# A change to a kernel

A Trainium2 kernel in Tile for eight cores. Each change is traced through the code before it is run; then its result is given, and at the end why.

## The inputs

From the reference program:

~~~python
D_MODEL = 2048
BATCH = 1
SEQ = 256
DEPTH = 2
GRID_W = 64
CTX_LEN = 256
N_MIXERS = 2
N_ATTN_LAYERS = (DEPTH + N_MIXERS - 1) // N_MIXERS
N_FOURIER_LAYERS = DEPTH // N_MIXERS
HEAD_DIM = 64
VALUE_DIM = 2 * HEAD_DIM
N_HEADS = D_MODEL // VALUE_DIM
Q_WIDTH = N_HEADS * 2 * HEAD_DIM
ATTN_WIDTH = N_HEADS * VALUE_DIM
ATTN_SCALE = HEAD_DIM ** -0.5
Q_BLOCK = 128
ROPE_THETA = 10000.0
ROPE_FREQS = HEAD_DIM // 4
FOURIER_GROUPS = 8
FOURIER_WIDTH = D_MODEL
FOURIER_GROUP_DIM = FOURIER_WIDTH // FOURIER_GROUPS
FFN_HIDDEN = ((8 * D_MODEL // 3 + 255) // 256) * 256
RMS_EPS = 1e-6
kernel_name = 'hybrid_diffattn_fnet_dit_trunk'
_drawn_inputs = setup_float32
def setup_float32(seed: int = 0) -> dict:
    key = jax.random.key(0)
    ks = jax.random.split(key, 16)
    nrm = jax.random.normal
    D = D_MODEL
    return {
        'x': nrm(ks[0], (BATCH, SEQ, D), jnp.float32),
        'c': nrm(ks[1], (BATCH, D), jnp.float32),
        'ctx': nrm(ks[2], (BATCH, CTX_LEN, D), jnp.float32),
        'c_ctx': nrm(ks[3], (D,), jnp.float32),
        'mod_w': nrm(ks[4], (DEPTH, D, 6 * D), jnp.float32) * (0.5 * D ** -0.5),
        'mod_b': 0.01 * nrm(ks[5], (DEPTH, 6 * D), jnp.float32),
        'norm_g': 1.0 + 0.05 * nrm(ks[6], (DEPTH, 4, D), jnp.float32),
        'ffn_w_gu': nrm(ks[7], (DEPTH, D, 2 * FFN_HIDDEN), jnp.float32) * D ** -0.5,
        'ffn_w_down': nrm(ks[8], (DEPTH, FFN_HIDDEN, D), jnp.float32) * FFN_HIDDEN ** -0.5,
        'attn_w_qkv': nrm(ks[9], (N_ATTN_LAYERS, D, 2 * Q_WIDTH + ATTN_WIDTH), jnp.float32) * D ** -0.5,
        'attn_w_o': nrm(ks[10], (N_ATTN_LAYERS, ATTN_WIDTH, D), jnp.float32) * ATTN_WIDTH ** -0.5,
        'attn_lambda': 0.1 * nrm(ks[11], (N_ATTN_LAYERS, 4, HEAD_DIM), jnp.float32),
        'attn_subln_g': 1.0 + 0.05 * nrm(ks[12], (N_ATTN_LAYERS, VALUE_DIM), jnp.float32),
        'four_w_in': nrm(ks[13], (N_FOURIER_LAYERS, D, FOURIER_WIDTH), jnp.float32) * D ** -0.5,
        'four_w_out': nrm(ks[14], (N_FOURIER_LAYERS, FOURIER_WIDTH, D), jnp.float32) * FOURIER_WIDTH ** -0.5,
    }
def setup_float32(seed=0):
    import zlib
    import numpy as np
    out = dict(_drawn_inputs(seed))
    spreads = {}
    factors = {}
    for name, (base, spread) in spreads.items():
        noise = np.random.default_rng([zlib.crc32(name.encode()), seed]).standard_normal(out[name].shape)
        drawn = base * np.exp(spread * noise) if base else spread * noise
        out[name] = __import__('jax').numpy.asarray(drawn.astype(out[name].dtype))
    for name, factor in factors.items():
        out[name] = (out[name] * factor).astype(out[name].dtype)
    return out
def setup_inputs():
    return {k: jnp.asarray(v).astype(jnp.bfloat16) for k, v in setup_float32(0).items()}
~~~

## The kernel

This version passes the check below. Parts that the changes do not touch are left out, as marked.

~~~python
import math
from contextlib import ExitStack
import numpy as np
import ml_dtypes
from concourse import mybir
import concourse.bass as bass
D = 2048
EPS = 1e-6
GROUPS = [list(range(8))]
def input_shard_spec():
    c = ("core_a", "core_b", "hbm")
    return {
        "norm_g": (None, None, c),
# ... lines 14 to 18 left out
def _tables():
    bf = ml_dtypes.bfloat16
# ... lines 21 to 27 left out
    rope = np.stack([np.cos(ang), np.sin(ang)], 1).astype(np.float32)
# ... lines 29 to 41 left out
    cs = np.concatenate([np.cos(th), np.sin(th), -np.sin(th)], 1) / 16
    dft = cs.reshape(2, 128, 768).transpose(1, 0, 2).copy().astype(bf)
    return consts, rope, dft, sel
def kernel(tc, ins, outs):
    nc = tc.nc
    bf = mybir.dt.bfloat16
# ... lines 48 to 50 left out
    AX = mybir.AxisListType
    ET = mybir.EngineType
    out = outs[0]
    SQD = math.sqrt(D)
# ... lines 55 to 57 left out
    rope_d = nc.inline_tensor(rope_np, name="k_rope")
    dft_d = nc.inline_tensor(dft_np, name="k_dft")
    sel_d = nc.inline_tensor(sel_np, name="k_sel")
    pid = nc.sync.partition_id()
    pida = nc.scalar.partition_id()
    def gate(inst, on):
        if on is not None:
            tc.add_manual_dep(
                inst.ins,
                on.ins.name,
                mybir.DependencyInfo(mybir.DependencyClass.Sync, mybir.DependencyReason.DATA),
                reason="order",
            )
    with ExitStack() as es:
        wp = es.enter_context(tc.sbuf_pool(name="w", bufs=7))
        cp = es.enter_context(tc.sbuf_pool(name="c", bufs=1))
        wk = es.enter_context(tc.sbuf_pool(name="wk", bufs=2))
        ap_ = es.enter_context(tc.sbuf_pool(name="act", bufs=1))
        pm = es.enter_context(tc.psum_pool(name="pm", bufs=8))
# ... lines 77 to 80 left out
        def load(t, src, on=None, eng=None):
            i = (eng or nc.sync).dma_start(out=t, in_=src)
            gate(i, on)
            if eng is None:
                if len(inflight) >= 4:
                    gate(i, inflight[-4])
                inflight.append(i)
            return i
        def dyn(src, c, s, lo, n):
            return src.rearrange("(k p) (s c) -> p k s c", p=128, c=c)[:, :, s, bass.ds(pid * (c // 8) + lo, n)]
        def load_k(w, src, on=None, parts=4):
            n = 16 // parts
            return [load(w[:, i * n : i * n + n], src[:, i * n : i * n + n], on) for i in range(parts)]
        def pe_tr(dst, src):
            nc.tensor.transpose(dst, src, ident)
        HB = [ap_.tile([128, 2, 8, 256], bf, name=f"hb{j}") for j in range(3)]
        hall = [HB[m // 2][:, m % 2] for m in range(6)]
        zbuf = ap_.tile([128, 2, 8, 256], bf, name="zbuf")
        sta = cp.tile([128, 4, 2, 8, 4], f32, name="sta")
# ... lines 100 to 102 left out
        cc = es.enter_context(tc.collective(
            replica_groups=GROUPS,
            shared_outs=[b[:] for b in HB] + [zbuf[:], sta[:], mm_[:], rmsall[:]], sems=50))
        nsent = [0]
        def send(dst, src, on=None):
            sem = cc.sems[nsent[0]]
            nsent[0] += 1
            inc = cc.remote_dma_broadcast_einops(dst, src, remote_sem=sem, repeat="R p f -> S p R f")
            gate(cc.last_trigger, on)
            cc.wait_inc(sem, inc, acquire=[dst])
        xin = wk.tile([128, 1024], bf, name="xin", tag="k2", bufs=4)
        dummy = cp.tile([1, 2], f32, name="dummy")
        nc.vector.memset(dummy[:], 0.0)
        nc.scalar.activation(dummy[:, 0:1], dummy[:, 1:2], ACT.Square)
        for w, nm, eng, pd in ((0, "x", None, pid), (1, "ctx", nc.scalar, pida)):
            for hf in range(2):
                load(xin[64 * hf + 32 * w : 64 * hf + 32 * w + 32, :],
                     ins[nm][0, bass.ds(pd * 32, 32), 1024 * hf : 1024 * hf + 1024], eng=eng)
        modw = {}
        def load_mod(i, s, on=None, parts=4):
            modw[i, s] = wtile()
            return load_k(modw[i, s], dyn(ins["mod_w"][i], 2048, s, 0, 256), on, parts)
        load_mod(0, 1)
        load_mod(0, 0)
        cst = cp.tile([128, 384], bf, name="cst")
        selt = cp.tile([128, 128], f32, name="selt")
        load(selt[:], sel_d[:, :], eng=nc.scalar)
        load(cst[:], consts_d[:, :], eng=nc.scalar)
# ... lines 131 to 139 stand in the diff
        ss = cp.tile([128, 2], f32, name="ss")
# ... lines 141 to 150 stand in the diff
        sse = cp.tile([128, 1], f32, name="sse")
        nc.vector.tensor_scalar(sse[:], ssp[:], D * EPS, None, ALU.add)
        r0 = cp.tile([128, 1], f32, name="r0")
        nc.gpsimd.tensor_tensor(r0[:], sse[:], mhalf[:, 0:1], ALU.pow)
        xs = wk.tile([128, 1024], bf, name="xs", tag="k2", bufs=4)
# ... lines 156 to 161 stand in the diff
        nc.scalar.activation(cth[:], vt_ps[:, 0:32], ACT.Tanh, scale=0.5)
        nc.vector.tensor_scalar(cth[:], cth[:], 0.5, 0.5, ALU.mult, ALU.add)
        cT = cp.tile([128, 32], bf, name="cT")
        nc.vector.tensor_tensor(cT[:], cth[:], vt_ps[:, 0:32], ALU.mult)
        vt = cp.tile([128, 41], f32, name="vt")
        nc.vector.tensor_copy(vt[:], vt_ps[:, 32:73])
        def g_own(i, n):
# ... lines 169 to 177 stand in the diff
        nc.scalar.activation(xpay[1][:], tpv[:, 1], ACT.Copy)
        def mod_thunks(i, s):
            ps = pm.tile([128, 2, 2], f32, name="mod_ps", tag="ps")
            w = modw[i, s]
            def mm(q, k):
                nc.tensor.matmul(ps[:, q, :], lhsT=w[:, k, 128 * q : 128 * q + 128], rhs=cT[:, k::16],
# ... lines 184 to 190 left out
        def mod_scale(dst, i, s, gi, j=0, ps=None):
            ps = ps if ps is not None else mod_mm(i, s)
            t = cp.tile([128, 2], f32, name=f"ms{i}{s}{j}")
            nc.vector.scalar_tensor_tensor(t[:], ps[:, :, j], 1.0, b_own(i, s), ALU.add, ALU.add)
            nc.vector.scalar_tensor_tensor(dst, t[:], SQD, g_own(i, gi), ALU.mult, ALU.mult)
            return ps
        def mod_shift(dst, i, s, ps=None):
            ps = ps if ps is not None else mod_mm(i, s)
            return ps, nc.vector.tensor_tensor(dst, ps[:, :, 0], b_own(i, s), ALU.add)
        def mod_gate(i, s, gi, ps=None):
# ... lines 201 to 203 left out
            nc.vector.tensor_tensor(t[:], ps[:, :, 0], b_own(i, s), ALU.add)
            nc.vector.scalar_tensor_tensor(a[:], t[:], SQD, g_own(i, gi), ALU.mult, ALU.mult)
            return a
        def weave(main, small, every=1, at=0):
            o, it = [], iter(small)
            for i, f in enumerate(main):
                o.append(f)
                if i >= at and (i - at) % every == 0:
                    g = next(it, None)
                    if g is not None:
                        o.append(g)
# ... lines 215 to 218 left out
        p_sh, _ = mod_shift(pay0[:, 2:4], 0, 0)
        last0 = nc.vector.tensor_tensor(pay0[:, 6:8], p_sh[:, :, 1], b_own(0, 0), ALU.add)
        wq, wk_, wv = wtile(), wtile(), wtile()
        qkv = ins["attn_w_qkv"][0]
        wqs = dyn(qkv, 2048, 0, 0, 256)
        load(wq[:, 0:4], wqs[:, 0:4], xready)
# ... lines 225 to 230 stand in the diff
        hTc = wtile()
        nc.gpsimd.memset(hTc[:, 0, 0:1], 0.0)
        send(xal, xpay[0][:].rearrange("p h j t -> p (h j t)"))
        send(m0, pay0[:])
        send(rmsall[:], rms0[:])
        send(xacv, xpay[1][:].rearrange("p h j t -> p (h j t)"), on=dk[0])
        load_k(wv, dyn(qkv, 2048, 2, 0, 256))
# ... lines 238 to 245 stand in the diff
            load_mod(0, s)
        wo = wtile()
        load_k(wo, ins["attn_w_o"][0].rearrange("(k p) n -> p k n", p=128))
        def load_gu(i, lo, n):
            gu = []
            for s in range(2):
                w = ap_.tile([128, 16, n], bf, name=f"gu{lo}", tag=f"gu{lo}", bufs=2)
                load_k(w, dyn(ins["ffn_w_gu"][i], 5632, s, lo, n), parts=8 if lo == 0 else 4)
                gu.append(w)
            return gu
        def load_dn(i):
            src = ins["ffn_w_down"][i].rearrange("(R h) n -> R h n", R=8)
            tiles = []
            for m in range(0, 6, 2):
                w = wtile()
                for j in range(2):
                    mm = m + j
                    n = 128 if mm < 5 else 64
                    for r0_ in (0, 4):
                        load(w[0:n, 8 * j + r0_ : 8 * j + r0_ + 4, :],
# ... lines 266 to 273 stand in the diff
        dft = ap_.tile([128, 2, 768], bf, name="dft")
        load(dft[:], dft_d[:, :, :])
        load_mod(1, 1)
        load_mod(1, 0)
        load_mod(1, 2)
        gu1 = [load_gu(1, 0, 384)]
        fout = wtile()
        load_k(fout, ins["four_w_out"][0].rearrange("(k p) n -> p k n", p=128))
        load_mod(1, 4)
        load_mod(1, 3)
        gu1.append(load_gu(1, 384, 320))
        load_mod(1, 5)
        dn1 = load_dn(1)
        hTl = ap_.tile([128, 16, 256], bf, name="hTl", tag="xT", bufs=2)
        def h_chunk(eng, dst, srcv, c, col):
            R, q = c // 2, c % 2
            src = srcv[:, :, 32 * c : 32 * c + 32]
            d = dst[:, c, :].rearrange("p (r t) -> p r t", r=8)
            sc, sh = m0[:, R, col + q : col + q + 1], m0[:, R, col + 2 + q : col + 3 + q]
            if eng == 0:
                nc.vector.tensor_scalar(d, src, sc, sh, ALU.mult, ALU.add)
# ... lines 295 to 298 left out
        qp = pm.tile([128, 2, 256], f32, name="qp", tag="ps")
        kp = pm.tile([128, 2, 256], f32, name="kp", tag="ps")
# ... lines 301 to 304 left out
        def rope_raw(ps, sc):
            raw = wk.tile([128, 2, 256], bf, name="raw", tag="k1", bufs=8)
            nc.scalar.activation(raw[:], ps[:], ACT.Copy, scale=sc)
            return raw
        def rope_apply(ps, raw, dst, sc):
            rp = pm.tile([128, 2, 256], f32, name="rp", tag="ps")
            nc.tensor.matmul(rp[:].rearrange("p a b -> p (a b)"), lhsT=rotm, rhs=raw[:].rearrange("p a b -> p (a b)"),
                             start=True, stop=True)
            t1 = wk.tile([128, 2, 256], f32, name="t1", tag="k2", bufs=4)
            t2 = wk.tile([128, 2, 256], f32, name="t2", tag="k2", bufs=4)
            nc.vector.scalar_tensor_tensor(t1[:], ps[:], sc, rope[:, 0:1, :].to_broadcast([128, 2, 256]), ALU.mult, ALU.mult)
            nc.vector.tensor_tensor(t2[:], rp[:], rope[:, 1:2, :].to_broadcast([128, 2, 256]), ALU.mult)
            nc.vector.tensor_tensor(dst, t1[:], t2[:], ALU.add)
        kT = ap_.tile([128, 2, 512], bf, name="kT")
        qT = ap_.tile([128, 2, 256], bf, name="qT", tag="qu")
# ... lines 320 to 324 left out
        rbp = pm.tile([128, 8, 32], f32, name="rbp", tag="ps")
        for R in range(8):
            nc.tensor.matmul(rbp[:, R, :], lhsT=rmsb[:, R : R + 1].to_broadcast([128, 128]), rhs=ident[:, 0:32],
# ... lines 328 to 330 left out
        xT = ap_.tile([128, 16, 256], bf, name="xT0", tag="xT", bufs=2)
        for c in range(16):
            nc.gpsimd.tensor_tensor(xT[:, c, :].rearrange("p (r t) -> p r t", r=8), xal[:, :, 32 * c : 32 * c + 32],
                                    rmst[:], ALU.mult)
# ... lines 335 to 343 left out
        nc.vector.tensor_tensor(lprod[:], lam4[:, :, 0, :], lam4[:, :, 1, :], ALU.mult)
        lsum = cp.tile([128, 2], f32, name="lsum")
        nc.vector.reduce_sum(lsum[:], lprod[:], AX.X)
# ... lines 347 to 350 left out
        sub08 = cp.tile([128, 1], f32, name="sub08")
        nc.vector.tensor_scalar(sub08[:], vt[:, 40:41], 0.8 * math.sqrt(128.0), None, ALU.mult)
        V = ap_.tile([128, 4, 256], bf, name="V")
        kcp = pm.tile([128, 2, 256], f32, name="kcp", tag="ps")
        for k in range(16):
            if k == 4:
                rope_apply(kp, rawk, kT[:, :, 0:256], 1.0)
# ... lines 358 to 363 stand in the diff
                for t in range(2):
                    nc.tensor.matmul(vp[:, t, :], lhsT=(hTl, hTc)[half][:, k, 128 * t : 128 * t + 128], rhs=wv[:, k, :],
                                     start=(k == 0 and t == 0), stop=(k == 15 and t == 1), skip_group_check=True)
        def at_scores(u):
            u["s"] = []
            for c in range(2):
                sp = pm.tile([128, 512], f32, name="sp", tag="ps")
                nc.tensor.matmul(sp[:], lhsT=qT[64 * c : 64 * c + 64, u["h"], 128 * u["t"] : 128 * u["t"] + 128],
                                 rhs=kT[64 * c : 64 * c + 64, u["h"], :], start=True, stop=True)
                u["s"].append(sp)
        def at_softmax(u):
            u["p"], u["d"], u["sm"] = [], [], wk.tile([128, 2], f32, name="sm")
            for c in range(2):
                mx = wk.tile([128, 1], f32, name=f"mx{c}")
                nc.vector.reduce_max(mx[:], u["s"][c][:], AX.X, negate=True)
                p = wk.tile([128, 512], bf, name=f"p{c}", tag="k1", bufs=8)
                nc.scalar.activation(p[:], u["s"][c][:], ACT.Exp, bias=mx[:], accum_out=u["sm"][:, c : c + 1])
                u["p"].append(p)
        def at_diag(u):
            rc = wk.tile([128, 2], f32, name="rc")
            nc.vector.reciprocal(rc[:], u["sm"][:])
            for c in range(2):
                d = wk.tile([128, 128], bf, name=f"dg{c}")
                nc.vector.tensor_scalar(d[:], ident, rc[:, c : c + 1], 1.0 if c == 0 else nlam[:], ALU.mult, ALU.mult)
                u["d"].append(d)
        def at_a(u):
            atp = pm.tile([128, 4, 128], f32, name="atp", tag="ps")
# ... lines 391 to 394 left out
            aT = wk.tile([128, 4, 128], bf, name="aT", tag="k1", bufs=8)
            nc.scalar.activation(aT[:], atp[:], ACT.Copy)
            u["aT"] = aT
        def at_o(us):
            op = pm.tile([128, 2, 128], f32, name="op", tag="ps")
            for u in us:
                for kt in range(4):
# ... lines 402 to 422 stand in the diff
        vp0 = pm.tile([128, 2, 256], f32, name="vp0", tag="ps")
        at_scores(U[0])
        at_softmax(U[0])
        v_mm(0, 0, 8, vp0)
        at_scores(U[1])
        at_diag(U[0])
        at_softmax(U[1])
        v_mm(0, 8, 16, vp0)
        nc.vector.tensor_copy(V[:, 0:2, :], vp0[:])
        vp1 = pm.tile([128, 2, 256], f32, name="vp1", tag="ps")
        at_a(U[0])
        at_scores(U[2])
        at_diag(U[1])
        at_softmax(U[2])
        v_mm(1, 0, 8, vp1)
        at_a(U[1])
        at_scores(U[3])
# ... lines 440 to 459 stand in the diff
        xb = wk.tile([128, 2, 256], bf, name="xb")
        nc.vector.tensor_copy(xb[:], tpo[:].rearrange("p q t j -> p q (t j)"))
        xx = wk.tile([128, 2, 256], bf, name="xx")
        nc.gpsimd.tensor_tensor(xx[:], xb[:], xb[:], ALU.mult)
        def run(mms, hooks=None):
            for i, f in enumerate(mms):
                if hooks and i in hooks:
                    hooks[i]()
                f()
            if hooks and len(mms) in hooks:
                hooks[len(mms)]()
        def proj(parts):
            yp = pm.tile([128, 2, 128], f32, name="yp", tag="ps")
            n = len(parts)
            def mm(idx, q):
                w, mv = parts[idx]
                nc.tensor.matmul(yp[:, q, :], lhsT=w[:, 128 * q : 128 * q + 128], rhs=mv,
                                 start=(idx == 0 and q == 0), stop=(idx == n - 1 and q == 1), skip_group_check=True)
            return yp, [lambda i=i, q=q: mm(i, q) for i in range(n) for q in range(2)]
        twos = cp.tile([128, 1], bf, name="twos")
        nc.vector.memset(twos[:], 2.0)
        class Passage:
            def __init__(self, idx, A, xb, xx, xT, mall):
                self.idx, self.A, self.xb, self.xx, self.xT, self.mall = idx, A, xb, xx, xT, mall
                self.x1 = ap_.tile([128, 16, 256], bf, name=f"x1_{idx}", tag="xT", bufs=2)
                self.hN = ap_.tile([128, 16, 258], bf, name=f"h_{idx}", tag="hN", bufs=1)
                self.xb1 = wk.tile([128, 2, 256], bf, name="xb")
# ... lines 487 to 492 stand in the diff
                d = self.h[T]
# ... lines 494 to 500 stand in the diff
                for j, (sq, v) in enumerate(parts):
                    for q in range(2):
                        nc.tensor.matmul(stp[:, j : j + 1], lhsT=sq[:, q, :], rhs=v, start=(q == 0), stop=(q == 1))
                stb = wk.tile([128, n], f32, name=nm)
                return stp, stb
            def s1(self, T):
                d = self.h[T]
                stp, stb = self.sums("st1", [(d["sq"], ones[:, 0:1])])
                nc.vector.tensor_scalar(stb[:], stp[:, 0:1], D * EPS / 8, None, ALU.add)
                send(sta[:, self.idx, T, :, 0:1], stb[:])
                send(zbuf[:, T], flat(d["z"][:]))
                d["zz"], d["xz"] = self.small("zz"), self.small("xz")
                nc.vector.tensor_tensor(d["zz"][:], d["z"][:], d["z"][:], ALU.mult)
                nc.vector.tensor_tensor(d["xz"][:], d["z"][:], self.xb[:, :, 128 * T : 128 * T + 128], ALU.mult)
            def s2(self, T):
                d = self.h[T]
                stp, stb = self.sums("st2", [(self.xx[:, :, 128 * T : 128 * T + 128], ones[:, 0:1]),
# ... lines 518 to 563 stand in the diff
                ts = slice(128 * T, 128 * T + 128)
                d = self.h[T]
                t = self.small("zr")
                nc.vector.tensor_tensor(t[:], d["z"][:], d["ryb"][:].to_broadcast([128, 2, 128]), ALU.mult)
                nc.vector.tensor_tensor(self.xb1[:, :, ts], self.xb[:, :, ts], t[:], ALU.add)
                nc.vector.tensor_tensor(self.xx1[:, :, ts], self.xb1[:, :, ts], self.xb1[:, :, ts], ALU.mult)
        MW = [128, 128, 128, 128, 128, 64]
        def gate_up(P, gu, hooks0, hooks1, extra, after):
            hN = P.hN
            def evac(m, ps):
                n = MW[m]
                bias = wk.tile([128, 3], f32, name="bias", tag="bias", bufs=4)
                for s in range(2):
                    nc.vector.tensor_copy(bias[0:n, s : s + 1], ps[s][0:n, 256:257])
                nc.vector.tensor_scalar(bias[0:n, 2:3], bias[0:n, 0:1], 0.5, None, ALU.mult)
                g, u = [wk.tile([128, 256], f32, name="gq", tag="k1", bufs=8) for _ in range(2)]
                nc.vector.tensor_tensor(g[0:n], ps[0][0:n, 0:256], P.r1b[0:n, 0, :], ALU.mult)
                sg = wk.tile([128, 256], bf, name="sg", tag="k1", bufs=8)
                nc.scalar.activation(sg[0:n, :], g[0:n, :], ACT.Tanh, scale=0.5, bias=bias[0:n, 2:3])
                nc.vector.tensor_tensor(u[0:n], ps[1][0:n, 0:256], P.r1b[0:n, 0, :], ALU.mult)
                hid = ap_.tile([128, 256], bf, name="hid", tag="hid", bufs=3)
                nc.vector.tensor_scalar(sg[0:n, :], sg[0:n, :], 0.5, 0.5, ALU.mult, ALU.add)
                a = wk.tile([128, 256], f32, name="ga", tag="k1", bufs=8)
                nc.vector.scalar_tensor_tensor(a[0:n, :], g[0:n, :], bias[0:n, 0:1], sg[0:n, :], ALU.add, ALU.mult)
                nc.vector.scalar_tensor_tensor(hid[0:n, :], u[0:n, :], bias[0:n, 1:2], a[0:n, :], ALU.add, ALU.mult)
                send(hall[m][0:n], hid[0:n, :])
            def mm(ps, m, k, s, t0, t1, first, last):
                n, off = MW[m], 128 * (m % 3)
                nc.tensor.matmul(ps[s][0:n, t0:t1], lhsT=gu[m // 3][s][:, k, off : off + n], rhs=hN[:, k, t0:t1],
                                 start=first, stop=last, skip_group_check=True)
            def banks():
                return [pm.tile([128, 257], f32, name="gp", tag="ps") for _ in range(2)]
            b3 = [banks() for _ in range(3)]
            run([lambda m=m, k=k, s=s: mm(b3[m], m, k, s, 0, 128, k == 0, False)
                 for k in range(16) for m in range(3) for s in range(2)], hooks0)
            n = 0
# ... lines 600 to 606 stand in the diff
                           for k in range(16) for s in range(2)], extra[m - 3]))
                evac(m, ps)
                after[m - 3]()
        def dn_parts(dn, T, ms=range(6)):
            return [(dn[m // 2][0 : MW[m], 8 * (m % 2) + R, :], hall[m][0 : MW[m], R, 128 * T : 128 * T + 128])
                    for m in ms for R in range(8)]
        nop = lambda: None
        def wo_parts(T):
            return [(wo[:, 2 * R + h, :], HB[0][:, T, R, 128 * h : 128 * h + 128]) for R in range(8) for h in range(2)]
        P1 = Passage(1, A1, xb, xx, xT, m1)
        y0, mms = proj(wo_parts(0))
# ... lines 618 to 642 stand in the diff
        y0, mm0 = proj(dn_parts(dn0, 0))
        y1, mm1 = proj(dn_parts(dn0, 1))
        scp, sct = mod_thunks(1, 1)
        shp, sht = mod_thunks(1, 0)
        run(weave(mm0[:64] + mm1[:32], sct + sht, at=24))
        mod_scale(pay2[:, 0:2], 1, 1, 0, ps=scp)
        mod_shift(pay2[:, 2:4], 1, 0, ps=shp)
        send(m2[:, :, 0:4], pay2[:])
        run(mm0[64:])
# ... lines 652 to 661 stand in the diff
        vb = ap_.tile([128, 2, 512], bf, name="vb", tag="rv")
        fbias = cp.tile([128, 2], f32, name="fbias")
        def fin_T(T, t0, t1):
            up = pm.tile([128, 2, t1 - t0], f32, name="up", tag="ps")
            for k in range(16):
                for q in range(2):
                    nc.tensor.matmul(up[:, q, :], lhsT=fin[:, k, 128 * q : 128 * q + 128], rhs=P2.hN[:, k, t0:t1],
                                     start=(k == 0 and q == 0), stop=(k == 15 and q == 1), skip_group_check=True)
            return up
        def fin_u(T, up):
            ts = slice(128 * T, 128 * T + 128)
            ur = wk.tile([128, 2, 128], f32, name="ur", tag="k1", bufs=8)
            nc.vector.tensor_tensor(ur[:], up[:, :, 0:128], P2.r1b[:, :, ts].to_broadcast([128, 2, 128]), ALU.mult)
            for q in range(2):
                nc.vector.tensor_scalar(uT[:, q, ts], ur[:, q, :], fbias[:, q : q + 1], None, ALU.add)
        def fin_v(T):
            ts = slice(128 * T, 128 * T + 128)
            vps = pm.tile([128, 512], f32, name="vps", tag="ps")
            for q in range(2):
                nc.tensor.matmul(vps[:], lhsT=uT[:, q, ts], rhs=dft[:, q, 0:512], start=(q == 0), stop=(q == 1))
            nc.scalar.activation(vb[:, T, 0:256], vps[:, 0:256], ACT.Copy)
# ... lines 683 to 693 stand in the diff
        fin_v(0)
        fin_v(1)
        fT = [ap_.tile([128, 2, 128], bf, name=f"fT{t}", tag=f"of{t}") for t in range(2)]
        for K in range(2):
            fp = pm.tile([128, 2, 128], f32, name="fp", tag="ps")
            n = 0
# ... lines 700 to 706 left out
            if K == 0:
                nc.scalar.activation(fT[K][:], fp[:], ACT.Copy)
# ... lines 709 to 711 left out
        P2.late(0)
        P2.late(1)
        pay3 = cp.tile([128, 4], f32, name="pay3")
        mod_scale(pay3[:, 0:2], 1, 4, 2)
        mod_shift(pay3[:, 2:4], 1, 3)
        send(m3[:, :, 0:4], pay3[:])
        def fo_parts(T):
            return [(fout[:, 2 * R + m, :], HB[0][:, T, R, 128 * m : 128 * m + 128]) for R in range(8) for m in range(2)]
        P3 = Passage(3, B1, P2.xb1, P2.xx1, P2.x1, m3)
        y0, mms = proj(fo_parts(0))
# ... lines 722 to 740 stand in the diff
        def nat(t):
            for c0 in (0, 8):
                tq = pm.tile([128, 8, 128], bf, name="tq", tag="ps")
# ... lines 744 to 750 stand in the diff
        nc.vector.tensor_copy(b2h[:, 0, :], B2[:])
        nc.vector.tensor_tensor(b2h[:, 1, :], B2[:], b2h[:, 0, :], ALU.subtract)
        gp = pm.tile([128, 256], f32, name="gbp", tag="ps")
        for q in range(2):
            for j in range(2):
                nc.tensor.matmul(gp[:, 128 * q : 128 * q + 128], lhsT=b2h[:, j, q : q + 1].to_broadcast([128, 128]),
                                 rhs=ident, start=(j == 0), stop=(j == 1))
        gb = wk.tile([128, 256], f32, name="gb", tag="k1", bufs=8)
        nc.vector.tensor_copy(gb[:], gp[:])
        yl = [pm.tile([128, 256], f32, name="yl", tag="ps") for _ in range(2)]
# ... lines 761 to 765 left out
        def last_y(T):
            sq = wk.tile([128, 256], bf, name="sql", tag="s5", bufs=12)
            ssl = wk.tile([128, 1], f32, name="ssl")
            nc.scalar.activation(sq[:], yl[T][:], ACT.Square, accum_out=ssl[:])
            zn = wk.tile([128, 256], bf, name="zn", tag="s5", bufs=12)
            nc.vector.tensor_tensor(zn[:], yl[T][:], gb[:], ALU.mult)
            send(sta[:, 0, T, :, 0:1], ssl[:])
            send(zbuf[:, T], zn[:])
        def last_out(T):
            S = wk.tile([128, 1], f32, name="Sf")
            nc.vector.reduce_sum(S[:], sta[:, 0, T, :, 0], AX.X)
            nc.vector.tensor_scalar(S[:], S[:], D * EPS, None, ALU.add)
            ry = wk.tile([128, 1], f32, name="ryf")
            nc.gpsimd.tensor_tensor(ry[:], S[:], mhalf[:, 0:1], ALU.pow)
            for hf in range(2):
                ob = wk.tile([128, 1024], bf, name="ob", tag="k2", bufs=4)
                zv = flat(zbuf[:, T, 4 * hf : 4 * hf + 4, :])
                xv = xnat[:, T, 1024 * hf : 1024 * hf + 1024]
                if hf == 0:
                    nc.vector.scalar_tensor_tensor(ob[:], zv, ry[:], xv, ALU.mult, ALU.add)
                else:
                    tm = wk.tile([128, 1024], bf, name="tm", tag="k2", bufs=4)
                    nc.scalar.activation(tm[:], zv, ACT.Copy, scale=ry[:])
                    nc.vector.tensor_tensor(ob[:], tm[:], xv, ALU.add)
# ... lines 790 to 798 left out
~~~

## The check

Each version is built for the chip and then run in the instruction-level simulator with its race detector on. The run must end, and the outputs must be finite and agree with the reference within bounds. A version can fail by a data race, a semaphore race, a deadlock, NaN or inf, wrong values, a read of memory that it has not written, or a refusal by the build. The simulator fills memory that was never written with NaN and refuses most reads of bytes that still belong to an earlier tile. Tile gives a tile its slot at its first write; tiles of one tag take their slots in the order in which the code first writes them, while other ready work may be reordered; a deadlock over slots is found when the kernel is built.

## Change 1, to the kernel above

~~~diff
--- before.py
+++ after.py
@@ -131,9 +131,14 @@
         ident, rotm, ones = cst[:, 0:128], cst[:, 128:256], cst[:, 256:384]
         vec = cp.tile([128, 128], bf, name="vec")
         nc.vector.memset(vec[:], 0.0)
-        load(vec[0:16, :], ins["c"][0].rearrange("(k p) -> k p", p=128), eng=nc.scalar)
-        load(vec[16:32, :], ins["c_ctx"].rearrange("(k p) -> k p", p=128), eng=nc.scalar)
-        load(vec[32:48, :], ins["norm_g"].rearrange("i n (q p) -> (i n q) p", p=128), eng=nc.scalar)
+        pidp = nc.gpsimd.partition_id()
+        load(vec[0:16, :], ins["c"][0].rearrange("(k p) -> k p", p=128), eng=nc.gpsimd)
+        load(vec[16:32, :], ins["c_ctx"].rearrange("(k p) -> k p", p=128), eng=nc.gpsimd)
+        load(vec[32:48, :], ins["norm_g"].rearrange("i n (q p) -> (i n q) p", p=128), eng=nc.gpsimd)
+        bsrc = ins["mod_b"].rearrange("i (s c) -> (i s) c", c=2048)
+        for q in range(2):
+            load(vec[48 + 12 * q : 60 + 12 * q, :], bsrc[:, bass.ds(pidp * 256 + q * 128, 128)], eng=nc.gpsimd)
+        load(vec[72:73, :], ins["attn_subln_g"][:, :], eng=nc.gpsimd)
         mhalf = cp.tile([128, 2], f32, name="mhalf")
         nc.vector.memset(mhalf[:], -0.5)
         junk = wk.tile([128, 1024], bf, name="junk", tag="k2", bufs=4)
@@ -141,10 +146,6 @@
         nc.scalar.activation(junk[:, 0:512], xin[:, 0:512], ACT.Square, accum_out=ss[:, 0:1])
         nc.vector.scalar_tensor_tensor(junk[:, 512:1024], xin[:, 512:1024], 1.0, xin[:, 512:1024], ALU.mult, ALU.mult,
                                        accum_out=ss[:, 1:2])
-        bsrc = ins["mod_b"].rearrange("i (s c) -> (i s) c", c=2048)
-        for q in range(2):
-            load(vec[48 + 12 * q : 60 + 12 * q, :], bsrc[:, bass.ds(pida * 256 + q * 128, 128)], eng=nc.scalar)
-        load(vec[72:73, :], ins["attn_subln_g"][:, :], eng=nc.scalar)
         ssp = pm.tile([128, 1], f32, name="ssp", tag="ps")
         for j in range(2):
             nc.tensor.matmul(ssp[:], lhsT=selt[:], rhs=ss[:, j : j + 1], start=(j == 0), stop=(j == 1))
@@ -156,6 +157,9 @@
         nc.vector.tensor_scalar(xs[:], xin[:], r0[:], None, ALU.mult)
         rms0 = cp.tile([128, 1], f32, name="rms0")
         nc.vector.tensor_tensor(rms0[:], sse[:], r0[:], ALU.mult)
+        tp = pm.tile([128, 8, 128], bf, name="tp", tag="ps")
+        for j in range(8):
+            pe_tr(tp[:, j, :], xs[:, 128 * j : 128 * j + 128])
         vt_ps = pm.tile([128, 128], bf, name="vt_ps", tag="ps")
         pe_tr(vt_ps[:], vec[:])
         cth = cp.tile([128, 32], f32, name="cth")
@@ -169,9 +173,6 @@
             return vt[:, (i * 4 + n) * 2 : (i * 4 + n) * 2 + 2]
         def b_own(i, s):
             return vt[:, 16 + i * 6 + s : 16 + i * 6 + s + 13 : 12]
-        tp = pm.tile([128, 8, 128], bf, name="tp", tag="ps")
-        for j in range(8):
-            pe_tr(tp[:, j, :], xs[:, 128 * j : 128 * j + 128])
         xpay = [wk.tile([128, 2, 8, 32], bf, name=f"xpay{w}", tag="k1", bufs=8) for w in range(2)]
         tpv = tp[:].rearrange("p j (h w t) -> p w h j t", h=2, w=2)
         xready = nc.vector.tensor_copy(xpay[0][:], tpv[:, 0])
@@ -225,6 +226,8 @@
         load(wq[:, 4:8], wqs[:, 4:8])
         load(wq[:, 8:12], wqs[:, 8:12], last0)
         load(wq[:, 12:16], wqs[:, 12:16])
+        rope = ap_.tile([128, 2, 256], f32, name="rope", tag="rv")
+        load(rope[:], rope_d[:, :, :])
         dk = load_k(wk_, dyn(qkv, 2048, 1, 0, 256))
         xal = HB[1][:].rearrange("p a r f -> p (a r f)").rearrange("p (r f) -> p r f", r=8)
         xacv = HB[2][:].rearrange("p a r f -> p (a r f)").rearrange("p (r f) -> p r f", r=8)
@@ -238,8 +241,6 @@
         xown = ap_.tile([128, 2, 256], bf, name="xown")
         for t in range(2):
             load(xown[:, t, :], ins["x"][0, 128 * t : 128 * t + 128, bass.ds(pid * 256, 256)])
-        rope = ap_.tile([128, 2, 256], f32, name="rope", tag="rv")
-        load(rope[:], rope_d[:, :, :])
         lamt = cp.tile([128, 256], bf, name="lamt")
         load(lamt[:], ins["attn_lambda"].rearrange("a b c -> (a b c)").partition_broadcast(128))
         for s in (4, 3, 2):
@@ -266,8 +267,9 @@
                              src[r0_ : r0_ + 4, 128 * mm : 128 * mm + n, :].rearrange("R p n -> p R n"))
                 tiles.append(w)
             return tiles
-        gu0 = [load_gu(0, 0, 384), load_gu(0, 384, 320)]
+        gu0 = [load_gu(0, 0, 384)]
         load_mod(0, 5)
+        gu0.append(load_gu(0, 384, 320))
         dn0 = load_dn(0)
         fin = wtile()
         load_k(fin, ins["four_w_in"][0].rearrange("(k p) n -> p k n", p=128))
@@ -358,6 +360,7 @@
             head_mm(kcp, wk_, hTc, k)
         nc.scalar.activation(kT[:, :, 256:512], kcp[:], ACT.Copy)
         oT = [ap_.tile([128, 2, 128], bf, name=f"oT{t}", tag=f"of{t}") for t in range(2)]
+        oready = []
         U = [dict(h=h, t=t) for t in range(2) for h in range(2)]
         def v_mm(half, k0, k1, vp):
             for k in range(k0, k1):
@@ -402,21 +405,21 @@
                     nc.tensor.matmul(op[:, u["h"], :], lhsT=u["aT"][:, kt, :],
                                      rhs=V[:, kt, 128 * u["h"] : 128 * u["h"] + 128], start=(kt == 0), stop=(kt == 3))
             oss = wk.tile([128, 2], f32, name="oss")
-            for h in range(2):
-                oj = wk.tile([128, 128], bf, name="oj")
-                nc.scalar.activation(oj[:], op[:, h, :], ACT.Square, accum_out=oss[:, h : h + 1])
+            oj = wk.tile([128, 2, 128], bf, name="oj", tag="s5", bufs=12)
+            nc.scalar.activation(oj[:, 0, :], op[:, 0, :], ACT.Square, accum_out=oss[:, 0:1])
+            nc.scalar.activation(oj[:, 1, :], op[:, 1, :], ACT.Square, accum_out=oss[:, 1:2])
             ose = wk.tile([128, 2], f32, name="ose")
             nc.vector.tensor_scalar(ose[:], oss[:], 128 * EPS, None, ALU.add)
             orr = wk.tile([128, 2], f32, name="orr")
             nc.gpsimd.tensor_tensor(orr[:], ose[:], mhalf[:], ALU.pow)
             return op, orr
         def at_n(T, op, orr):
-            on = wk.tile([128, 2, 128], bf, name="on")
+            on = wk.tile([128, 2, 128], bf, name="on", tag="s5", bufs=12)
             otp = pm.tile([128, 2, 128], bf, name="otp", tag="ps")
             for h in range(2):
                 nc.vector.tensor_scalar(on[:, h, :], op[:, h, :], orr[:, h : h + 1], None, ALU.mult)
                 pe_tr(otp[:, h, :], on[:, h, :])
-            nc.vector.tensor_scalar(oT[T][:], otp[:], sub08[:], None, ALU.mult)
+            oready.append(nc.vector.tensor_scalar(oT[T][:], otp[:], sub08[:], None, ALU.mult))
             send(HB[0][:, T], flat(oT[T][:]))
         def flat(t):
             return t.rearrange("p a b -> p (a b)")
@@ -440,20 +443,21 @@
         at_diag(U[2])
         at_softmax(U[3])
         v_mm(1, 8, 16, vp1)
-        nc.vector.tensor_copy(V[:, 2:4, :], vp1[:])
+        nc.scalar.activation(V[:, 2, :], vp1[:, 0, :], ACT.Copy)
+        nc.vector.tensor_copy(V[:, 3, :], vp1[:, 1, :])
         tpo = pm.tile([128, 2, 2, 128], bf, name="tpo", tag="ps")
         for q in range(2):
             for t in range(2):
                 pe_tr(tpo[:, q, t, :], xown[:, t, 128 * q : 128 * q + 128])
+        o0 = at_o(U[0:2])
         at_diag(U[3])
-        o0 = at_o(U[0:2])
         at_a(U[2])
         at_a(U[3])
+        o1 = at_o(U[2:4])
         at_n(0, *o0)
-        o1 = at_o(U[2:4])
+        at_n(1, *o1)
         pay1 = cp.tile([128, 4], f32, name="pay1")
         mod_scale(pay1[:, 0:2], 0, 4, 2)
-        at_n(1, *o1)
         mod_shift(pay1[:, 2:4], 0, 3)
         send(m1[:, :, 0:4], pay1[:])
         A1 = mod_gate(0, 2, 1)
@@ -487,6 +491,8 @@
                 self.xx1 = wk.tile([128, 2, 256], bf, name="xx")
                 self.h = [dict(), dict()]
                 self.r1b = wk.tile([128, 1, 256], bf, name="r1b")
+                self.sy = wk.tile([128, 2], f32, name="sy")
+                self.ry = wk.tile([128, 2], bf, name="ry")
             def small(self, nm):
                 return wk.tile([128, 2, 128], bf, name=nm, tag="s5", bufs=12)
             def a(self, T, yp):
@@ -494,7 +500,7 @@
                 d["z"], d["sq"] = self.small("z"), self.small("sq")
                 nc.scalar.activation(d["sq"][:], yp[:], ACT.Square)
                 for q in range(2):
-                    nc.vector.tensor_scalar(d["z"][:, q, :], yp[:, q, :], self.A[:, q : q + 1], None, ALU.mult)
+                    self.zi = nc.vector.tensor_scalar(d["z"][:, q, :], yp[:, q, :], self.A[:, q : q + 1], None, ALU.mult)
             def sums(self, nm, parts):
                 n = len(parts)
                 stp = pm.tile([128, 3], f32, name="stp", tag="ps")
@@ -518,46 +524,56 @@
                                              (d["zz"], ones[:, 0:1]), (d["xz"], twos[:])])
                 nc.vector.tensor_copy(stb[:], stp[:])
                 send(sta[:, self.idx, T, :, 1:4], stb[:])
-            def spread(self, r, dst):
+            def b1a(self, T):
+                d = self.h[T]
+                nc.vector.reduce_sum(self.sy[:, T : T + 1], sta[:, self.idx, T, :, 0], AX.X)
+                nc.gpsimd.tensor_tensor(self.ry[:, T : T + 1], self.sy[:, T : T + 1], mhalf[:, 0:1], ALU.pow)
+            def b1b(self, T):
+                d = self.h[T]
+                d["ryb"] = wk.tile([128, 1, 128], bf, name="ryb")
                 bp = pm.tile([128, 128], f32, name="bp", tag="ps")
-                nc.tensor.matmul(bp[:], lhsT=r[:, 0:1].to_broadcast([128, 128]), rhs=ident, start=True, stop=True)
-                nc.vector.tensor_copy(dst, bp[:])
-            def b1(self, T):
-                d = self.h[T]
-                d["sy"] = wk.tile([128, 1], f32, name="sy")
-                nc.vector.reduce_sum(d["sy"][:], sta[:, self.idx, T, :, 0], AX.X)
-                d["ry"] = wk.tile([128, 1], bf, name="ry")
-                nc.gpsimd.tensor_tensor(d["ry"][:], d["sy"][:], mhalf[:, 0:1], ALU.pow)
-                d["ryb"] = wk.tile([128, 1, 128], bf, name="ryb")
-                self.spread(d["ry"], d["ryb"][:, 0, :])
-            def b2(self, T):
-                d = self.h[T]
-                S = wk.tile([128, 3], f32, name="S")
-                nc.vector.reduce_sum(S[:], sta[:, self.idx, T, :, 1:4].rearrange("p r s -> p s r"), AX.X)
-                qy = wk.tile([128, 1], f32, name="qy")
-                nc.vector.reciprocal(qy[:], d["sy"][:])
-                nc.vector.scalar_tensor_tensor(qy[:], S[:, 1:2], qy[:], S[:, 0:1], ALU.mult, ALU.add)
-                e = wk.tile([128, 1], f32, name="e")
-                nc.vector.scalar_tensor_tensor(e[:], d["ry"][:], S[:, 2:3], qy[:], ALU.mult, ALU.add)
-                nc.vector.tensor_scalar(e[:], e[:], D * EPS, None, ALU.add)
-                r1 = wk.tile([128, 1], bf, name="r1")
-                nc.gpsimd.tensor_tensor(r1[:], e[:], mhalf[:, 0:1], ALU.pow)
-                self.spread(r1, self.r1b[:, 0, 128 * T : 128 * T + 128])
-            def c(self, T, gs):
+                nc.tensor.matmul(bp[:], lhsT=self.ry[:, T : T + 1].to_broadcast([128, 128]), rhs=ident, start=True, stop=True)
+                nc.vector.tensor_copy(d["ryb"][:, 0, :], bp[:])
+            def b2a(self):
+                S = wk.tile([128, 2, 3], f32, name="S")
+                nc.vector.reduce_sum(S[:], sta[:, self.idx, :, :, 1:4].rearrange("p t r s -> p t s r"), AX.X)
+                qy = wk.tile([128, 2], f32, name="qy")
+                nc.vector.reciprocal(qy[:], self.sy[:])
+                nc.vector.tensor_tensor(qy[:], S[:, :, 1], qy[:], ALU.mult)
+                nc.vector.scalar_tensor_tensor(qy[:], S[:, :, 0], D * EPS, qy[:], ALU.add, ALU.add)
+                e = wk.tile([128, 2], f32, name="e")
+                nc.vector.tensor_tensor(e[:], self.ry[:], S[:, :, 2], ALU.mult)
+                nc.vector.tensor_tensor(e[:], e[:], qy[:], ALU.add)
+                self.r1 = wk.tile([128, 2], bf, name="r1")
+                nc.gpsimd.tensor_tensor(self.r1[:], e[:], mhalf[:], ALU.pow)
+            def b2b(self):
+                bp = pm.tile([128, 256], f32, name="bp", tag="ps")
+                for T in range(2):
+                    nc.tensor.matmul(bp[:, 128 * T : 128 * T + 128], lhsT=self.r1[:, T : T + 1].to_broadcast([128, 128]),
+                                     rhs=ident, start=True, stop=True)
+                nc.vector.tensor_copy(self.r1b[:, 0, :], bp[:])
+            def c(self, T):
                 ts = slice(128 * T, 128 * T + 128)
                 zv = zbuf[:, T].rearrange("p r (q t) -> p (r q) t", q=2)
-                for g in gs:
+                t = {}
+                def mul(g):
+                    t[g] = wk.tile([128, 4, 128], bf, name="tt", tag="k1", bufs=8)
+                    nc.vector.tensor_tensor(t[g][:], zv[:, 4 * g : 4 * g + 4, :],
+                                            self.h[T]["ryb"][:].to_broadcast([128, 4, 128]), ALU.mult)
+                def add(g):
                     cs = slice(4 * g, 4 * g + 4)
-                    t = wk.tile([128, 4, 128], bf, name="tt", tag="k1", bufs=8)
-                    nc.vector.tensor_tensor(t[:], zv[:, cs, :], self.h[T]["ryb"][:].to_broadcast([128, 4, 128]), ALU.mult)
-                    nc.vector.tensor_tensor(self.x1[:, cs, ts], self.xT[:, cs, ts], t[:], ALU.add)
+                    nc.vector.tensor_tensor(self.x1[:, cs, ts], self.xT[:, cs, ts], t[g][:], ALU.add)
+                def gain(g):
                     for j in range(4):
                         c, q = 4 * g + j, j % 2
                         sc = self.mall[:, c // 2, q : q + 1]
-                        if j % 2 == 0:
+                        if j == 0 or (j == 2 and g % 2 == 0):
                             nc.vector.tensor_scalar(self.hN[:, c, ts], self.x1[:, c, ts], sc, None, ALU.mult)
                         else:
                             nc.scalar.activation(self.hN[:, c, ts], self.x1[:, c, ts], ACT.Copy, scale=sc)
+                order = [(mul, 0), (mul, 1), (add, 0), (mul, 2), (add, 1), (gain, 0), (mul, 3), (add, 2), (gain, 1),
+                         (add, 3), (gain, 2), (gain, 3)]
+                return [lambda f=f, g=g: f(g) for f, g in order]
             def shift_vec(self):
                 nc.vector.tensor_copy(self.hN[:, :, 256].rearrange("p (r q) -> p r q", q=2), self.mall[:, :, 2:4])
             def late(self, T):
@@ -600,7 +616,9 @@
             for m in range(3):
                 run([lambda k=k, s=s: mm(b3[m], m, k, s, 128, 257, False, k == 15)
                      for k in range(16) for s in range(2)], hooks1[m])
-                evac(m, b3[m])
+                if m > 0:
+                    evac(m - 1, b3[m - 1])
+            evac(2, b3[2])
             for m in range(3, 6):
                 ps = banks()
                 run(weave([lambda k=k, s=s: mm(ps, m, k, s, 0, 257, k == 0, k == 15)
@@ -618,25 +636,27 @@
         run(mms)
         P1.a(0, y0)
         y1, mms = proj(wo_parts(1))
-        run(mms, {12: lambda: P1.s1(0), 28: lambda: P1.s2(0)})
+        run(mms, {10: lambda: P1.s1(0), 28: lambda: P1.s2(0)})
         P1.a(1, y1)
+        P1.s1(1)
+        P1.b1a(0)
+        P1.b1b(0)
         P1.shift_vec()
-        P1.s1(1)
-        P1.s2(1)
-        P1.b1(0)
-        P1.c(0, range(4))
+        c0 = P1.c(0)
+        run(c0[:8])
+        P1.b1a(1)
+        run(c0[8:])
         def h1a():
-            P1.b1(1)
-            P1.c(1, range(4))
+            P1.b1b(1)
+            run(P1.c(1))
+            P1.b2a()
         def h1b():
             P1.late(0)
             P1.late(1)
-            P1.b2(0)
-            P1.b2(1)
         pay2 = cp.tile([128, 4], f32, name="pay2")
         A2p, A2t = mod_thunks(0, 5)
         A2 = []
-        gate_up(P1, gu0, {48: h1a}, [{31: h1b}, None, None], [[], A2t, []],
+        gate_up(P1, gu0, {14: lambda: P1.s2(1), 44: h1a}, [None, {31: P1.b2b}, {31: h1b}], [[], A2t, []],
                 [nop, lambda: A2.append(mod_gate(0, 5, 3, A2p)), nop])
         A2 = A2[0]
         P2 = Passage(2, A2, P1.xb1, P1.xx1, P1.x1, m2)
@@ -652,10 +672,12 @@
         P2.a(0, y0)
         B1p, B1t = mod_thunks(1, 2)
         run(weave(mm1[32:], B1t, at=20),
-            {14: lambda: P2.s1(0), 36: lambda: (P2.s2(0), P2.shift_vec()), 92: lambda: P2.b1(0)})
-        P2.c(0, range(2))
+            {11: lambda: P2.s1(0), 28: lambda: (P2.s2(0), P2.shift_vec(), P2.b1a(0)), 92: lambda: P2.b1b(0)})
+        c0 = P2.c(0)
+        run(c0[:4])
         P2.a(1, y1)
-        P2.c(0, range(2, 4))
+        P2.s1(1)
+        run(c0[4:])
         B1 = mod_gate(1, 2, 1, B1p)
         P2.s1(1)
         uT = ap_.tile([128, 2, 256], bf, name="uT", tag="qu")
@@ -683,11 +705,14 @@
             nc.vector.tensor_copy(vb[:, T, 256:512], vps[:, 256:512])
         up0 = fin_T(0, 0, 128)
         P2.s2(1)
-        P2.b2(0)
-        P2.b1(1)
-        P2.c(1, range(4))
-        P2.b2(1)
+        P2.b1a(1)
+        P2.b1b(1)
+        c1 = P2.c(1)
+        run(c1[:6])
+        P2.b2a()
+        run(c1[6:])
         up1 = fin_T(1, 128, 257)
+        P2.b2b()
         nc.vector.tensor_copy(fbias[:], up1[:, :, 128])
         fin_u(0, up0)
         fin_u(1, up1)
@@ -722,19 +747,20 @@
         run(mms)
         P3.a(0, y0)
         y1, mms = proj(fo_parts(1))
-        run(mms, {12: lambda: P3.s1(0), 28: lambda: P3.s2(0)})
+        run(mms, {10: lambda: P3.s1(0), 28: lambda: P3.s2(0)})
         P3.a(1, y1)
+        P3.s1(1)
+        P3.b1a(0)
+        P3.b1b(0)
         P3.shift_vec()
-        P3.s1(1)
-        P3.s2(1)
-        P3.b1(0)
-        P3.c(0, range(4))
+        c0 = P3.c(0)
+        run(c0[:8])
+        P3.b1a(1)
+        run(c0[8:])
         def h3a():
-            P3.b1(1)
-            P3.c(1, range(4))
-        def h3b():
-            P3.b2(0)
-            P3.b2(1)
+            P3.b1b(1)
+            run(P3.c(1))
+            P3.b2a()
         B2p, B2t = mod_thunks(1, 5)
         B2 = []
         xnat = wtile()[:].rearrange("p a b -> p (a b)").rearrange("p (t n) -> p t n", t=2)
@@ -744,7 +770,7 @@
                 for c in range(8):
                     pe_tr(tq[:, c, :], P3.x1[:, c0 + c, 128 * t : 128 * t + 128])
                 nc.vector.tensor_copy(xnat[:, t, 128 * c0 : 128 * c0 + 1024], flat(tq[:]))
-        gate_up(P3, gu1, {48: h3a}, [{31: h3b}, None, None], [[], B2t, []],
+        gate_up(P3, gu1, {14: lambda: P3.s2(1), 44: h3a}, [None, {31: P3.b2b}, None], [[], B2t, []],
                 [lambda: nat(0), lambda: (nat(1), B2.append(mod_gate(1, 5, 3, B2p))), nop])
         B2 = B2[0]
         b2h = cp.tile([128, 2, 2], bf, name="b2h")
~~~

### Trace

1. The hunks, in order.
 - 131/141: the `vec` loads move to `eng=nc.gpsimd` with a `pidp` from that engine.
 - 156/169: `tp` transposes move ahead of `vt_ps` (tag "ps").
 - 225/238: the `rope` load moves up. 266: the second `gu0` load goes after `load_mod(0, 5)`.
 - 358: `oready` list. 402: `oj`, `on` join tag "s5" (12 slots).
 - 440: the `vp1` evacuation is split over two engines; `at_o`, `at_n`, `at_diag` are reordered.
 - 487/494: `sy`, `ry` become [128,2] per passage. 518: `b1`/`b2`/`spread` become `b1a`, `b1b`, `b2a`, `b2b`; `c` returns 12 thunks.
 - 600: `evac(m)` lags one block. 618 and 722: new hooks for P1 and P3.
 - 652: P2 hooks, `run(c0[:4])`, `P2.a(1, y1)`, an added `P2.s1(1)`, `run(c0[4:])`; the context below still holds `P2.s1(1)`. 683: P2 tail order.

2. Loads. `load(vec[48 + 12 * q : 60 + 12 * q, :], bsrc[...pidp...], eng=nc.gpsimd)` is a plain copy. Rows 0-15, 16-31, 32-47, 48-71 and 72 are disjoint, and `vector.memset(vec)` still comes first. With `eng` set, `inflight` is untouched. `pe_tr(vt_ps[:], vec[:])` is the first reader and Tile tracks those writes. Closed.

3. `tp` is written after `xs` exists, and `tpv` is read later under the same name. `rope` keeps tag "rv"; the later user of that tag is `vb`, long after `rope_apply`. Closed.

4. `gu0`. Counting the printed `wtile` order gives mod(0,1), mod(0,0), wq, wk_, wv, hTc, mod 4, 3, 2, wo, mod 5. With 7 slots mod(0,5) waits for a release among the earliest tiles, at latest `wk_`, whose last use is `kcp`. Attention does not need the second `gu0` half, so gating it behind mod(0,5) makes no cycle.

5. Attention. `oj[:, 0, :]` and `oj[:, 1, :]` are separate writes. ScalarE and VectorE both read the `vp1` bank; Tile serialises two engines in one bank of a tensor. `at_o(U[0:2])` needs `aT` of U[0] and U[1], both printed before it, and V complete, which the two evacuations give. `at_o(U[2:4])` follows `at_a(U[2])` and `at_a(U[3])`. Closed.

6. Arithmetic of `b2a`. Before: e = ry·S2 + S1/sy + S0 + D·EPS. Now: qy = S1/sy, then (S0 + D·EPS) + qy, then ry·S2 + qy. Same value. The reduce reads `sta[:, idx, :, :, 1:4]` as p,t,s,r into [128,2,3]: shapes agree. `r1` is [128,2] and `mhalf` [128,2]. The GpSimd operands are all SBUF. Closed.

7. PSUM in `gate_up`. Could the lag of `evac` make a cycle? `evac(0)` needs `r1b`, written by `b2b`, which needs a bank. `b3` holds 6 of 8. The hooks take `stp` at 14, `bp` at 44, and `b2b`'s `bp` in block 1. In strict rotation the third extra tile would need b3[0][0], which waits for `evac(0)`. The old code also wrote three extra `bp` tiles before any `evac`, so strict rotation would already have stopped it; slots come from those free. `stp` is released by its copy, so `b2b` has a bank. `b2b` at hook 31 of m=1 precedes `evac(0)`, printed after that run. Closed.

8. Hook order for P1. First run: index 14 `s2(1)`, index 44 `b1b(1)`, `c(1)`, `b2a`. `b1a(1)` ran between `c0[:8]` and `c0[8:]`, so `sy[:,1]` and `ry[:,1]` exist. The first run reads hN columns 0:128 from `c(0)`; columns 128:257 are read only afterwards. `late` follows in block 2. P3 has the same form, but without `late`. Closed.

9. "s5" slots. P1 takes 10 tiles: z, sq, zz, xz twice and two zr. P2 takes 12 with the extra zz and xz of a second `s1(1)`. At each reuse the tile 12 back is already read by then. No cycle.

10. P2: is `s1(1)` really called twice? Added: `P2.s1(1)` / `run(c0[4:])`, between `P2.a(1, y1)` and `B1 = mod_gate(...)`; then the unchanged line `P2.s1(1)`. Yes. P1 and P3 call theirs once. Each call does `send(sta[:, self.idx, T, :, 0:1], stb[:])` and `send(zbuf[:, T], flat(d["z"][:]))`. So every core writes `sta[:,2,1,R,0]` and its slice of `zbuf[:,1]` in all cores twice.

11. Do the semaphores run out? Printed sends: 4 at the start, 2 `at_n`, 3 for m1 to m3, 18 for passages, 12 `hid`, 4 in `last_y`, making 43; the `fT` sends are in left-out lines, about 2. Two more give about 47 under `sems=50`. Each send takes its own `cc.sems[nsent[0]]`, so no wait mixes increments.

12. Values: both sends carry the same z and the same sum, since `d["z"]` and `d["sq"]` are unchanged. The recomputed `zz` and `xz` replace the dictionary entries before `s2(1)`. Wrong numbers would not follow.

13. What orders core S's second write into core P's `zbuf[:,1]` after its first? P's reads wait on both semaphores through `acquire=[dst]`, so the readers are safe. The writes need S to know that the first landed at P. S's own wait on the first semaphore shows only that the peers' copies arrived at S, not that S's arrived at P. Peer P may send its own first copy without having received S's. The `on` gate is absent in both sends. Both sends read `d["z"]`, and two reads order nothing.

14. Could the `stb` slot force an order? With `bufs=2` the second `s1(1)` tile takes the slot of an earlier tile (`st1` of T=0, or `st2` of T=0 if the tag is the variable), not the one the first `s1(1)` is sending. For `zbuf` there is no new source tile at all. No wait on the first send's landing at the peers arises from printed lines.

15. Would queue order serve? The Trainium skill's DMA page says two DMAs through the same engine are not ordered, that a later descriptor may finish while an earlier one has not finished writing, and that only the completion semaphore orders them. So the two writes to the same bytes are concurrent.

16. For contrast, across passages a rewrite of `zbuf` is separated by reads, then `hid` or `fT` exchanges from every peer, received before the next z exists. The repeated `s1(1)` has no such exchange between its two sends.

17. Remaining: P2's tail has `b1a(1)`, `b1b(1)`, `c1[:6]`, `b2a`, `c1[6:]`, `fin_T(1)`, `b2b`, `fin_u`, and `r1b` is written before `fin_u`. `ryb` for both halves lives until `late`. Closed.

18. Forecast: the one fault is the duplicated `P2.s1(1)`, whose second pair of remote writes lands on the bytes of the first pair with nothing ordering them. Values would agree, so the race detector is where it should show, as a write-write data race on `sta` or `zbuf`. The remaining doubt is whether the remote send, whose inner workings are not printed, waits for its predecessor.

Verdict before the run: it fails with a data race (chance of passing: 17 in 100).

### Result

The version failed with a data race.

~~~text
concourse.bass_interp.WorkerRaceCondition: Worker process crashed during simulation: 1 (exit code 1), 2 (exit code 1), 3 (exit code 1), 4 (exit code 1), 5 (exit code 1), 6 (exit code 1), 7 (exit code 1), 8 (exit code 1)
Worker 1 raised bass_rust.RaceCondition: Multi-core race on sta_119: prior op issued by core 2, current op issued by core 2 (detected on core 0)
WRITE(sta_119) without proper synchronization with prior op WRITE(sta_119) that updates collective_23_88 to 14, but this WRITE only waited on collective_23_88 >= 0.
Prior Instruction I-2036 :  PL RemoteDMABroadcastHostgenTriggerAnt wait:S[DVE_88]>=215 out=[dt.float32@sta_119_set+160:[[256, 128], [4, 8]]] in=[dt.float32@st1_2034_set:[[1, 128], [1, 1]]] contiguous_bytes=4 remote_sem=124 remote_sem_name=collective_23_88 local_sem_update=SyncUpdate(sync_type='semaphore', id=151, ant_name='DMAHOSTGEN0_88', update_mode='sem-add-imm', update_value=16, update_reg=None) src_stride_d=0 src_stride_i=262144 src_stride_j=0 dst_stride_s=16 dst_stride_i=262144 dst_stride_j=0 dim_i=128 dim_j=1 dst_shared=False cce=0 cce_dtype=0 replica_group_size=8 port_peer_only=False   [cut]
Current Instruction I-2074 :  PL RemoteDMABroadcastHostgenTriggerAnt wait:S[DVE_88]>=230 out=[dt.float32@sta_119_set+160:[[256, 128], [4, 8]]] in=[dt.float32@st1_2072_set:[[1, 128], [1, 1]]] contiguous_bytes=4 remote_sem=126 remote_sem_name=collective_25_88 local_sem_update=SyncUpdate(sync_type='semaphore', id=173, ant_name='DMAHOSTGEN2_88', update_mode='sem-add-imm', update_value=16, update_reg=None) src_stride_d=0 src_stride_i=262144 src_stride_j=0 dst_stride_s=16 dst_stride_i=262144 dst_stride_j=0 dim_i=128 dim_j=1 dst_shared=False cce=0 cce_dtype=0 replica_group_size=8 port_peer_only=False [cut]
Prior Instruction Traceback:
File "kernel.py", line 679, in kernel
P2.s1(1)
File "kernel.py", line 516, in s1
send(sta[:, self.idx, T, :, 0:1], stb[:])
File "kernel.py", line 110, in send
[cut]
~~~

## Trying a fix

Steps 10 and 13 found this fault: I-2036 and I-2074 are the `sta` sends of the two `P2.s1(1)` calls, both by core 2, on `collective_23_88` and `collective_25_88`. Deleting the old call after `mod_gate` leaves one send and keeps the earlier place the change wanted.

~~~diff
--- before.py
+++ after.py
@@ -680,5 +680,4 @@
         run(c0[4:])
         B1 = mod_gate(1, 2, 1, B1p)
-        P2.s1(1)
         uT = ap_.tile([128, 2, 256], bf, name="uT", tag="qu")
         vb = ap_.tile([128, 2, 512], bf, name="vb", tag="rv")
~~~

With one call, each core writes `sta[:, 2, 1]` column 0 and `zbuf[:, 1]` once in this passage, as in P1 and P3, where `s1(1)` stands once each. Two sends fewer leaves the semaphore list under 50, and tag "s5" gets two tiles fewer. The remaining risk is a fault in the later, unreached part: the new P2 tail, the P3 hooks or slots there. Nothing printed points to one, so it weighs little. Chance of passing: 91 in 100.

The patched version passed the check.

The pass confirms that the second call was the fault and that nothing behind it fails the check; the patched version was not run on a chip. The patch cures: the second pair of writes is gone, and the change loses nothing. Deleting the added call instead would give up the earlier send. "Leaves the semaphore list under 50" rests partly on left-out lines: the printed sends are 43, and those of `fT` are a guess.

## Why change 1 failed

A core may write a peer's bytes again only when the second write is ordered after the landing of the first, for instance by a wait on something that the peer sends after it has received the first. `cc.wait_inc` gives no such order between two sends: here it executes nothing, and this core's later reads and writes of the buffers in `acquire=` wait for what arrives at this core, not at the peers. The rule comes from the message and from what `wait_inc` does. Before the change, one `s1(1)` per passage protected these lines.

On a chip only the checker objects, as far as the printed code shows: both sends carry equal sums and equal z, so either landing order leaves the same bytes. Not run.

The trace in hindsight. The forecast before the first run was right. Steps 10, 13 and 15 decided it, and they hold.

Step 18's doubt, whether a remote send waits for its predecessor, is settled for this pair as far as the landing goes: the detector found the second write not ordered after the landing of the first at the peer. Step 11's total rested partly on left-out lines for the `fT` sends, and step 14 left the `stb` tag open; neither bears on the pair reported. The patched version's pass agrees with the places that the trace closed.

To carry over. When a change moves a call that broadcasts into peers' buffers, check that the old call is gone: two pushes to the same remote bytes need an order that puts the second after the landing of the first, for instance through something that the receiver sends in between, even if the data are equal.
